# A change to a kernel

A Trainium2 kernel in Tile for eight cores. Each change is traced through the code before it is run; then its result is given, and at the end why.

## The inputs

From the reference program:

~~~python
D_MODEL = 1024
BATCH = 1
SEQ = 2048
DEPTH = 1
GRID_W = 64
CTX_LEN = 256
HEAD_DIM = 64
D_MIX = D_MODEL
A_WIDTH = D_MIX // 4
B_WIDTH = 3 * D_MIX // 8
C_WIDTH = D_MIX - A_WIDTH - B_WIDTH
A_BLOCKS = A_WIDTH // HEAD_DIM
B_HEADS = B_WIDTH // HEAD_DIM
C_HEADS = C_WIDTH // HEAD_DIM
CONV_W = 4
CONV_PAD_LEFT = 2
LRU_C = 8.0
GLA_RANK = 16
GLA_TAU = 16.0
CHUNK = 64
D_FF = 4 * D_MODEL
POS_BASE = 10000.0
EPS = 1e-6
SPLIT_SIZES = [A_WIDTH] * 2 + [B_WIDTH] * 4 + [GLA_RANK] + [C_WIDTH] * 4 + [C_HEADS] * 4
D_IN = sum(SPLIT_SIZES)
kernel_name = "hybrid_rglru_gla_mlstm_dit"
_drawn_inputs = setup_float32
def setup_float32(seed: int = 0) -> dict:
    key = jax.random.key(0)
    ks = jax.random.split(key, 24)
    def nrm(k, shape, s):
        return s * jax.random.normal(k, shape, jnp.float32)
    x = nrm(ks[0], (BATCH, SEQ, D_MODEL), 1.0)
    c = nrm(ks[1], (BATCH, D_MODEL), 1.0)
    ctx = nrm(ks[2], (BATCH, CTX_LEN, D_MODEL), 1.0)
    c_ctx = nrm(ks[3], (D_MODEL,), 1.0)
    ada_w = nrm(ks[4], (DEPTH, D_MODEL, 6 * D_MODEL), D_MODEL ** -0.5)
    ada_b = nrm(ks[5], (DEPTH, 6 * D_MODEL), 0.01)
    norm1_g = 1.0 + nrm(ks[6], (DEPTH, D_MODEL), 0.02)
    norm2_g = 1.0 + nrm(ks[7], (DEPTH, D_MODEL), 0.02)
    w_in = nrm(ks[8], (DEPTH, D_MODEL, D_IN), D_MODEL ** -0.5)
    conv_w = nrm(ks[9], (DEPTH, CONV_W, A_WIDTH), CONV_W ** -0.5)
    conv_b = nrm(ks[10], (DEPTH, A_WIDTH), 0.01)
    lru_gate_w = nrm(ks[11], (DEPTH, 2, 2, A_BLOCKS, HEAD_DIM, HEAD_DIM), HEAD_DIM ** -0.5)
    lru_gate_b = nrm(ks[12], (DEPTH, 2, 2, A_WIDTH), 0.01)
    p = jax.random.uniform(ks[13], (DEPTH, 2, A_WIDTH), jnp.float32, 0.9, 0.999)
    lru_lambda = jnp.log(p) - jnp.log1p(-p)
    gla_w2 = nrm(ks[14], (DEPTH, 2, GLA_RANK, B_WIDTH), GLA_RANK ** -0.5)
    gla_b2 = 2.0 + nrm(ks[15], (DEPTH, 2, B_WIDTH), 0.1)
    i_bias = nrm(ks[16], (DEPTH, 2, C_HEADS), 0.1)
    f_bias = jnp.linspace(3.0, 6.0, C_HEADS, dtype=jnp.float32) + nrm(ks[17], (DEPTH, 2, C_HEADS), 0.1)
    mlstm_gate_b = jnp.stack([i_bias, f_bias], axis=2)
    head_norm_g = 1.0 + nrm(ks[18], (DEPTH, D_MIX), 0.02)
    w_out = nrm(ks[19], (DEPTH, D_MIX, D_MODEL), D_MIX ** -0.5)
    mlp_w1 = nrm(ks[20], (DEPTH, D_MODEL, D_FF), D_MODEL ** -0.5)
    mlp_w2 = nrm(ks[21], (DEPTH, D_FF, D_MODEL), D_FF ** -0.5)
    final_g = 1.0 + nrm(ks[22], (D_MODEL,), 0.02)
    return {"x": x, "c": c, "ctx": ctx, "c_ctx": c_ctx, "ada_w": ada_w, "ada_b": ada_b,
            "norm1_g": norm1_g, "norm2_g": norm2_g, "w_in": w_in, "conv_w": conv_w, "conv_b": conv_b,
            "lru_gate_w": lru_gate_w, "lru_gate_b": lru_gate_b, "lru_lambda": lru_lambda,
            "gla_w2": gla_w2, "gla_b2": gla_b2, "mlstm_gate_b": mlstm_gate_b, "head_norm_g": head_norm_g,
            "w_out": w_out, "mlp_w1": mlp_w1, "mlp_w2": mlp_w2, "final_g": final_g}
def setup_float32(seed=0):
    import zlib
    import numpy as np
    out = dict(_drawn_inputs(seed))
    spreads = {}
    factors = {'ada_b': 2.709,
     'norm1_g': 3.212,
     'norm2_g': 11.104,
     'conv_b': 8.0,
     'lru_gate_b': 51.105,
     'head_norm_g': 22.028,
     'final_g': 8.161}
    for name, (base, spread) in spreads.items():
        noise = np.random.default_rng([zlib.crc32(name.encode()), seed]).standard_normal(out[name].shape)
        drawn = base * np.exp(spread * noise) if base else spread * noise
        out[name] = __import__('jax').numpy.asarray(drawn.astype(out[name].dtype))
    for name, factor in factors.items():
        out[name] = (out[name] * factor).astype(out[name].dtype)
    return out
def setup_inputs():
    return {k: jnp.asarray(v).astype(jnp.bfloat16) for k, v in setup_float32(0).items()}
~~~

## The kernel

This version passes the check below. Parts that the changes do not touch are left out, as marked.

~~~python
import math
import numpy as np
import ml_dtypes
import concourse.bass as bass
from concourse import mybir
from concourse.replica_groups import get_cc_xor_peer_info
BF = mybir.dt.bfloat16
F32 = mybir.dt.float32
AF = mybir.ActivationFunctionType
ALU = mybir.AluOpType
AX = mybir.AxisListType
GROUPS = [list(range(8))]
NPBF = ml_dtypes.bfloat16
NT = 294
L0 = 2
C0 = 261
LR = 290
EPS = 1e-6
def input_shard_spec():
    s = ("core_a", "core_b", "hbm")
    return {"ada_w": (None, None, s), "ada_b": (None, s)}
def _consts():
# ... lines 23 to 32 left out
    def tab(idx):
        a = (np.float32(idx) * freqs).astype(np.float32)
        return np.concatenate([np.sin(a), np.cos(a)]).astype(np.float32)
    def hl(v):
        hi = v.astype(NPBF).astype(np.float32)
        return hi, v - hi
# ... lines 39 to 93 left out
def kernel(tc, ins, outs):
    nc = tc.nc
    V, A, T, G = nc.vector, nc.scalar, nc.tensor, nc.gpsimd
# ... lines 97 to 102 left out
    pid = nc.sync.partition_id()
    def dma(o, i):
        return nc.sync.dma_start(out=o, in_=i)
    def tt(o, a, b, op, e=V):
        e.tensor_tensor(out=o, in0=a, in1=b, op=op)
    def ts(o, a, s1, s2, op0, op1=None, e=V):
        if op1 is None:
            e.tensor_scalar(out=o, in0=a, scalar1=s1, scalar2=None, op0=op0)
        else:
            e.tensor_scalar(out=o, in0=a, scalar1=s1, scalar2=s2, op0=op0, op1=op1)
    def stt(o, a, s, b, op0, op1):
        V.scalar_tensor_tensor(out=o, in0=a, scalar=s, in1=b, op0=op0, op1=op1)
    tanhs = []
    NOSYNC = mybir.DependencyInfo(mybir.DependencyClass.NoSync, mybir.DependencyReason.DATA)
    def act(o, i, f, bias=0.0, scale=1.0, accum=None):
        kw = {} if accum is None else dict(accum_out=accum)
        x = A.activation(o, i, f, bias=bias, scale=scale, **kw)
        if f == AF.Tanh:
            tanhs.append(x)
    def mm(o, l, r, st, sp):
        T.matmul(o, lhsT=l, rhs=r, start=st, stop=sp)
    with tc.sbuf_pool(name="w", bufs=1) as W, tc.sbuf_pool(name="s", bufs=1) as P, \
            tc.psum_pool(name="ps", bufs=4) as PS, \
            tc.psum_pool(name="pp", bufs=4) as PJ:
        def ps(shape, dt=F32):
            return PS.tile(shape, dt, name="ps", tag="ps")
        def pj(shape, dt=F32):
            return PJ.tile(shape, dt, name="pj", tag="pj")
        def table(i):
            return A.add_instruction(mybir.InstLoadActFuncSet(
                act_func_set_id=i, name=nc.get_next_instruction_name(), engine=mybir.EngineType.Activation))
        table(6)
        vecs = P.tile([32, 128], BF, name="vecs")
        vecs2 = P.tile([64, 128], BF, name="vecs2")
        V.memset(vecs[:], 0.0)
        V.memset(vecs2[:], 0.0)
        VR = {}
        vn = [0, 0]
        def vec(key, ap, n, g=1):
            VR[key] = (g, vn[g])
            dma((vecs, vecs2)[g][vn[g]:vn[g] + n, :], ap)
            vn[g] += n
        cbt = [P.tile([128, 1024 if i == 1 else x.shape[1]], BF, name="cb%d" % i) for i, x in enumerate(cbn)]
        def C(k, rows=128):
            g, o, n = co[k]
            return cbt[g][0:rows, o:o + n]
        def wt(i, shape, nm):
            return W.tile(shape, BF, name=nm, tag="a%d" % i)
# ... lines 151 to 168 left out
        rt = P.tile([12, 512], BF, name="rt", tag="lf")
# ... lines 170 to 183 left out
        wsm = W.tile([128, 8, 40], BF, name="wsm")
        dma(wsm[:, :, 0:16], win[:, :, 2048:2064])
        dma(wsm[:, :, 16:40], win[:, :, 3600:3624])
        w2p = P.tile([32, 2, 384], BF, name="w2p", tag="w2p")
# ... lines 188 to 190 left out
        pc = P.tile([128, 40], F32, name="pc")
        cf = P.tile([128, cfn.shape[1]], F32, name="cf")
        def CF(k):
            o, n = fo[k]
            return cf[:, o:o + n]
        mine = P.tile([128, 6, 2], F32, name="mine")
        gbias = P.tile([128, 1], F32, name="gbias")
        onecol = P.tile([128, 1], F32, name="onecol")
        V.memset(onecol[:], 1.0)
        epsc = P.tile([128, 1], F32, name="epsc")
        V.memset(epsc[:], EPS)
        tiny = P.tile([128, 1], F32, name="tiny")
        V.memset(tiny[:], 1e-30)
        def rstd_of(ss, n, shape):
            r = P.tile(shape, F32, name="rstd", tag="rstd%d" % shape[1], bufs=2)
            act(r[:], ss, AF.Ln, bias=epsc[0:shape[0]], scale=1.0 / n)
            act(r[:], r[:], AF.Exp, scale=-0.5)
            return r
        vf = P.tile([128, 96], F32, name="vf")
        def vecT(g):
            vv, n = (vecs, vecs2)[g], (32, 64)[g]
            pv = ps([128, 128], BF)
            T.transpose(pv[:, 0:n], vv[:], C("ident")[0:n, 0:n])
            V.tensor_copy(vf[:, 32 * g:32 * g + n], pv[:, 0:n])
        vecT(0)
        def VF(k, n):
            g, o = VR[k]
            return vf[:, 32 * g + o:32 * g + o + n]
        cact = P.tile([128, 2, 8], BF, name="cact")
        ce = P.tile([128, 16], F32, name="ce")
# ... lines 221 to 229 left out
        hT = P.tile([128, 8, NT], BF, name="hT", tag="hT")
        x32 = P.tile([128, 2, 1024], F32, name="x32")
        pts, xfs, xns = {}, {}, {}
        for t in (0, 1, 2):
            n = 38 if t == 2 else 128
            src = x3b[:] if t == 2 else xb[:, t, :]
            if t == 2:
                x3f = P.tile([38, 1024], F32, name="x3f", tag="q1")
# ... lines 238 to 249 left out
        for t in (0, 1, 2):
            n = 38 if t == 2 else 128
            xf = xfs[t]
            ss = P.tile([128, 1], F32, name="ss", tag="ss", bufs=2)
            junk = P.tile([128, 1024], BF, name="junk", tag="junk")
            act(junk[0:n, :], xf, AF.Square, accum=ss[0:n])
            r = rstd_of(ss[0:n], 1024, [n, 1])
            xn = P.tile([128, 1024], BF, name="xn", tag="t2k", bufs=3)
# ... lines 258 to 267 left out
        mods = P.tile([128, 8, 12], F32, name="mods")
# ... lines 269 to 278 left out
        selp = P.tile([128, 12, 64], BF, name="selp")
        G.tensor_copy(selp[:], C("oh").unsqueeze(2).to_broadcast([128, 12, 64]))
        selpf = P.tile([128, 12, 64], F32, name="selpf", tag="Y")
# ... lines 282 to 284 left out
        wl = {}
# ... lines 286 to 291 left out
        wg = P.tile([128, 8, 128], BF, name="wg")
        V.memset(wg[:], 0.0)
        lgw = ins["lru_gate_w"][0].rearrange("d g (t hh) i e -> hh i (d g t) e", hh=2)
        for hh in range(2):
# ... lines 296 to 298 left out
        def mod(m, v):
            return modv[:, m * 8:(m + 1) * 8, v]
        s1 = P.tile([128, 2, 8], F32, name="s1")
        h1 = P.tile([128, 2, 8], F32, name="h1")
# ... lines 303 to 305 left out
        s2 = P.tile([128, 8], F32, name="s2")
        stt(s2[:], mod(4, 0), 1.0, VF("n2", 8), ALU.add, ALU.mult)
        for t in (0, 1, 2):
            pt = pts[t]
            if t == 2:
                def bc(x, m):
                    return x.unsqueeze(2).to_broadcast([128, 8, m])
                for (o, a, m, v) in ((259, 0, 35, 1), (0, 35, 2, 0), (258, 37, 1, 0)):
                    tmp = P.tile([128, 8, 35], F32, name="htmp", tag="htmp", bufs=1)
# ... lines 315 to 323 left out
        def bcast_mods():
            gsrc = P.tile([128, 16], BF, name="gsrc")
            for i, m in enumerate((2, 5)):
                V.tensor_copy(gsrc[:, 8 * i:8 * i + 8], mod(m, 0))
            pg = ps([16, 128], BF)
            T.transpose(pg[:], gsrc[:], C("ident"))
            grow = P.tile([16, 128], BF, name="grow")
            V.tensor_copy(grow[:], pg[:])
            res = []
            for i, tag in enumerate(("tr", "cb1")):
                gb = P.tile([128, 1024], BF, name="gb%d" % i, tag=tag)
                for hf in range(2):
                    pg = ps([128, 512])
                    for j4 in range(4):
                        j = i * 8 + hf * 4 + j4
                        mm(pg[:, j4 * 128:(j4 + 1) * 128], C("ident")[0:16, j:j + 1].to_broadcast([16, 128]), grow[:], True, True)
                    A.copy(gb[:, hf * 512:(hf + 1) * 512], pg[:])
                res.append(gb)
            return res
        sp = P.tile([128, 4], F32, name="sp")
        spt = P.tile([128, 4], F32, name="spt")
# ... lines 345 to 349 left out
        nsp = P.tile([128, 4], F32, name="nsp")
        ts(nsp[:], sp[:], -1.0, None, ALU.mult)
        dgc = P.tile([128, 8, 128], BF, name="dgc", tag="t2k", bufs=3)
        for j in range(8):
            ts(dgc[:, j, :], C("ident"), VF("cw", 8)[:, j:j + 1], None, ALU.mult)
        NP = 292
        tr = P.tile([128, 4, NP], BF, name="tr", tag="tr")
        aa = P.tile([128, 4, NP], F32, name="aa", tag="aa")
        tu = P.tile([128, 4, NP], BF, name="tu", tag="tu")
        bx = P.tile([128, 4, NP], BF, name="bx", tag="bx")
# ... lines 360 to 362 left out
        Cb = P.tile([128, 6, 130], BF, name="Cb")
        G.memset(Cb[:], 0.0)
        hb = P.tile([128, 8], F32, name="hb")
        ts(hb[:], VF("lgb", 8), 0.5, None, ALU.mult)
        hgh = P.tile([128, 8], F32, name="hgh")
        ts(hgh[:], VF("hg", 8), 0.5, None, ALU.mult)
        V.tensor_copy(gbias[:], VF("gb", 1))
        ts(gbias[0:32, :], CF("ident")[0:32, 22:23], gbias[0:32, :], None, ALU.add)
        wm = P.tile([128, 8, 128], BF, name="wm", tag="qi")
# ... lines 372 to 374 left out
        NF = 291
        def projT(w, a, c0=L0, n=NF):
            p = pj([128, 512])
            for k in range(8):
                mm(p[:, 0:n], w[:, k, a:a + 128], hT[:, k, c0:c0 + n], k == 0, k == 7)
            return p
        CT = C0 - L0
        pmisc = projT(wm, 0)
        mrow = P.tile([128, 288], F32, name="mrow", tag="mrow")
        act(mrow[:, 0:256], pmisc[:, 0:256], AF.Identity, bias=gbias[:])
        act(mrow[:, 256:288], pmisc[:, CT:CT + 32], AF.Identity, bias=gbias[:])
        lrb = P.tile([32, 288], BF, name="lrb")
        V.tensor_copy(lrb[:], mrow[0:32, :])
        msg2 = P.tile([128, 36], F32, name="msg2")
        xab = P.tile([128, 2, NT], BF, name="xab")
# ... lines 390 to 394 left out
        xc = P.tile([128, 2, NF], BF, name="xc")
# ... lines 396 to 400 left out
        R = 38
        lf = P.tile([R, 288], F32, name="lf", tag="lf")
        lt = P.tile([R, 288], F32, name="lt", tag="lt")
# ... lines 404 to 407 left out
        Fc = P.tile([R, 288], F32, name="Fc")
# ... lines 409 to 412 left out
        gs = P.tile([R, 288], F32, name="gs")
        tt(gs[:], mrow[64:64 + R, :], Fc[:], ALU.subtract)
        gmx = P.tile([R, 2], F32, name="gmx")
        V.reduce_max(gmx[:, 0:1], gs[:, 0:256], axis=AX.X)
        V.reduce_max(gmx[:, 1:2], gs[:, 256:288], axis=AX.X)
        st = P.tile([R, 4], F32, name="st")
# ... lines 419 to 429 left out
        ngm = P.tile([R, 2], F32, name="ngm")
        ts(ngm[:], gmx[:], -1.0, None, ALU.mult)
        ee = P.tile([R, 288], BF, name="ee")
# ... lines 433 to 438 left out
        eeT = P.tile([128, 3, R], BF, name="eeT")
        V.tensor_copy(eeT[:, 0:2, :], pe[:, 0:2, 0:R])
        V.tensor_copy(eeT[0:32, 2, :], pe[0:32, 2, 0:R])
        pg = ps([128, 2, 64])
        for c in range(2):
            T.transpose(pg[:, c, 0:R], gs[:, c * 128:(c + 1) * 128], CF("ident")[0:R, 0:R])
        gT = P.tile([128, 2, R], F32, name="gT")
        V.tensor_copy(gT[:], pg[:, :, 0:R])
        mid = P.tile([128, 6, 2], F32, name="mid")
        strt = P.tile([128, 6], F32, name="strt")
        endd = P.tile([128, 6], F32, name="endd")
        cend = P.tile([128, 6], F32, name="cend")
        cst = P.tile([128, 6], F32, name="cst")
        cend16 = P.tile([128, 6], F32, name="cend16")
        eq = P.tile([128, 6, 256], BF, name="eq", tag="eq")
        ek = P.tile([128, 6, 256], BF, name="ek", tag="ek")
        ekc = P.tile([128, 6, 32], BF, name="ekc")
        for d in range(2):
            la = P.tile([128, 3, LR], F32, name="la", tag=("la", "q2")[d])
            Pc = P.tile([128, 3, LR], F32, name="Pc", tag=("Pc", "q1")[d])
            az = P.tile([128, 3, LR], F32, name="az", tag=("az", "ve")[d])
# ... lines 460 to 484 left out
            rel = P.tile([128, 3, 256], F32, name="rel", tag=("az", "ve")[d])
# ... lines 486 to 496 left out
        fe = P.tile([128, 3, 6, 2], F32, name="fe")
        tt(fe[:, 0, :, :], mid[:], strt[:].unsqueeze(2).to_broadcast([128, 6, 2]), ALU.subtract)
        tt(fe[:, 1, :, :], endd[:].unsqueeze(2).to_broadcast([128, 6, 2]), mid[:], ALU.subtract)
        tt(fe[:, 2, 0:3, 0], mid[:, 0:3, 1], mid[:, 0:3, 0], ALU.subtract)
        tt(fe[:, 2, 3:6, 0], mid[:, 3:6, 0], mid[:, 3:6, 1], ALU.subtract)
        V.memset(fe[:, 2, :, 1], 0.0)
        act(fe[:], fe[:], AF.Exp, scale=1.0 / 16)
        ev2 = P.tile([128, 8, 36], F32, name="ev2")
        with tc.collective(replica_groups=GROUPS, shared_outs=[ev2[:]], sems=1) as cc:
            (r,) = cc.sems
            inc = cc.remote_dma_broadcast_einops(ev2[:], msg2[:], remote_sem=r, repeat="R p f -> S p R f")
            cc.wait_inc(r, inc, acquire=[ev2[:]])
        rs = P.tile([128, 2, 4], F32, name="rs")
        lru = P.tile([128, 16], F32, name="lru")
        hl = P.tile([128, 4, NP], BF, name="hl", tag="tr")
        ti = P.tile([128, 4, NP], BF, name="ti", tag="ti")
        with tc.issue_after(lastln.ins):
            for d in range(2):
                for t in range(2):
                    i = d * 2 + t
                    pr = ps([128, 512])
                    mm(pr[:, 0:NF], wg[:, d * 4 + t, :], xc[:, t, :], True, True)
                    act(tr[:, i, 0:NF], pr[:, 0:NF], AF.Tanh, bias=hb[:, d * 4 + t:d * 4 + t + 1], scale=0.5)
                    pi = ps([128, 512])
# ... lines 521 to 528 left out
            a2_ = P.tile([128, 4, NP], BF, name="asq", tag="tr")
# ... lines 530 to 550 left out
        kbT = P.tile([128, 3, NF], BF, name="kbT", tag="kbT")
        kcT = P.tile([128, 3, NF], BF, name="kcT", tag="kcT")
        vb = P.tile([128, 3, 384], BF, name="vb", tag="vb")
        vc = P.tile([128, 3, 6, 65], BF, name="vc", tag="vc")
# ... lines 555 to 572 left out
        ve = P.tile([128, 3, 2, 6, 65], BF, name="ve", tag="ve")
# ... lines 574 to 577 left out
        ktok = P.tile([128, 3, 3, 128], BF, name="ktok", tag="ktok")
# ... lines 579 to 584 left out
        MC = 236
        msg3 = P.tile([128, 8, MC], BF, name="msg3", tag="m3")
# ... lines 587 to 593 left out
        def msgv(off):
            return msg3[:, :, off:off + 48].rearrange("p s (t c) -> p t s c", c=8)
        def mview(pt):
            return pt[:, :, 0:64].rearrange("p t (s c) -> p t s c", c=8)
        def m4(off, src):
            V.tensor_copy(msgv(off), mview(src))
# ... lines 600 to 608 left out
        kd = P.tile([128, 6, 288], BF, name="kd", tag="kd")
# ... lines 610 to 612 left out
        kdt = P.tile([128, 3, 6, 128], BF, name="kdt", tag="q2")
# ... lines 614 to 628 left out
        ut = P.tile([128, 2, 6, 64], F32, name="ut", tag="q1")
# ... lines 630 to 633 left out
        ux = P.tile([128, 6, 128], BF, name="ux")
        V.memset(ux[:], 0.0)
        for d in range(2):
            for hh in range(2):
                b = slice(64 * hh, 64 * hh + 64)
                tt(ux[b, d * 3:d * 3 + 3, 64 * hh:64 * hh + 64], pu[d][b, d * 3:d * 3 + 3, :],
                   fe[b, 2, d * 3:d * 3 + 3, 0:1].to_broadcast([64, 3, 64]), ALU.mult)
        rc3 = P.tile([128, 8, MC], BF, name="rc3", tag="rc3")
        with tc.collective(replica_groups=GROUPS, shared_outs=[rc3[:]], sems=1) as cc:
            (r,) = cc.sems
            inc = cc.remote_dma_broadcast_einops(rc3[:], msg3[:], remote_sem=r, rearrange="R p S f -> S p R f")
            cc.wait_inc(r, inc, acquire=[rc3[:]])
        Sb = P.tile([128, 6, 128], BF, name="Sb", tag="ktok")
        G.memset(Sb[:], 0.0)
        qbT = P.tile([128, 3, 256], BF, name="qbT", tag="qbT")
        qcT = P.tile([128, 3, 256], BF, name="qcT")
        for (w, dst) in ((wl["qb"], qbT), (wl["qc"], qcT)):
            for p in range(3):
                pq = projT(w, p * 128, L0, 256)
                act(dst[:, p, :], pq[:, 0:256], AF.Copy, scale=0.125)
        Fs = P.tile([128, 12, 17], F32, name="Fs", tag="Fs")
        ms = P.tile([128, 6, 17], F32, name="ms")
# ... lines 656 to 659 left out
        def order(x, d):
            return x if d == 0 else x[:, :, ::-1]
# ... lines 662 to 667 left out
        ma = P.tile([128, 6, 17], F32, name="ma")
        fl = "p a b -> p (a b)"
        V.tensor_tensor_scan(ma[:].rearrange(fl), Fs[:, 6:12, :].rearrange(fl), ms[:].rearrange(fl), 0.0, ALU.add, ALU.max)
        AA = P.tile([128, 12, 17], F32, name="AA")
        BB = P.tile([128, 6, 17], F32, name="BB")
# ... lines 673 to 680 left out
        for m in range(2):
            x_ = P.tile([128, 6, 8, 17], F32, name="AXf%d" % m, tag=("az", "ax1")[m])
# ... lines 683 to 685 left out
        def own(dst, src, n, nm):
            t_ = P.tile([128, 2 * n, 17], F32, name="own_" + nm)
            tt(t_[:].rearrange("p (d n) s -> p d n s", d=2), src.rearrange("p (d n) s -> p d n s", d=2),
               ohm.unsqueeze(2).to_broadcast([128, 2, n, 17]), ALU.mult)
            V.reduce_sum(dst, t_[:], axis=AX.X)
        mo = P.tile([128, 6], F32, name="mo")
# ... lines 692 to 696 left out
        mor = P.tile([R, 1], F32, name="mor")
        V.tensor_copy(mor[:], pmr[:])
        U8 = []
        for m in range(2):
            x_ = P.tile([128, 6, 8, 17], F32, name="U8%d" % m, tag=("la", "Pc")[m])
# ... lines 702 to 718 left out
        So = P.tile([128, 12, 8, 17], BF, name="So", tag="m3")
# ... lines 720 to 722 left out
        msg4 = P.tile([128, 8, 96], BF, name="msg4", tag="w2p")
        for m in (1, 0):
            for d in range(2):
# ... lines 726 to 729 left out
                if m == 1:
                    act(o, s, AF.Copy)
                else:
                    V.tensor_copy(o, s)
        rc4 = P.tile([128, 8, 96], BF, name="rc4", tag="kbT")
        with tc.collective(replica_groups=GROUPS, shared_outs=[rc4[:]], sems=1) as cc:
            (r,) = cc.sems
            inc = cc.remote_dma_broadcast_einops(rc4[:], msg4[:], remote_sem=r, rearrange="R p S f -> S p R f")
            cc.wait_inc(r, inc, acquire=[rc4[:]])
        gT2 = P.tile([128, 8, 256], BF, name="gT2", tag="q1")
        GC = 0.044715
        with tc.issue_after(lastax.ins), tc.issue_after(lastscan.ins):
            for j in (2, 3, 4, 5, 6, 7, 0, 1):
                w, a = ((wl["ga"], j), (wl["gb"], j - 2), (wl["oc"], j - 5))[0 if j < 2 else 1 if j < 5 else 2]
                pg = projT(w, a * 128, L0, 256)
                th = P.tile([128, 256], BF, name="th", tag=("xab", "xc", "lrb")[j % 3])
                hs = hgh[:, j:j + 1]
                if j < 5:
                    xs = P.tile([128, 256], F32, name="xs", tag="tm", bufs=3)
                    act(xs[:], pg[:, 0:256], AF.Copy, scale=hs)
                if j < 2:
                    x2 = P.tile([128, 256], F32, name="x2g", tag="tm", bufs=3)
                    act(x2[:], pg[:, 0:256], AF.Square)
                    stt(x2[:], x2[:], 1.0 / GC, pg[:, 0:256], ALU.add, ALU.mult)
                    act(th[:], x2[:], AF.Tanh, scale=GC * math.sqrt(2.0 / math.pi))
                else:
                    act(th[:], pg[:, 0:256], AF.Tanh, scale=0.5)
                if j < 5:
                    stt(gT2[:, j, :], th[:], 1.0, xs[:], ALU.add, ALU.mult)
                else:
                    ts(gT2[:, j, :], th[:], 1.0, hs, ALU.add, ALU.mult)
        evl = P.tile([128, 8, 16], F32, name="evl", tag="htmp")
        tt(evl[:], rc3[:, :, 204:220], rc3[:, :, 220:236], ALU.add)
        nus = P.tile([128, 6, 17], F32, name="nus")
        V.memset(nus[:, :, 0:1], 0.0)
        las = P.tile([128, 2, 4, 17], F32, name="las")
        V.memset(las[:, :, :, 0:1], 0.0)
        for d in range(2):
            for (stp, x) in ((1, 1), (9, 0)):
                s = rc3[:, :, 192 + 6 * x + 3 * d:192 + 6 * x + 3 * d + 3].rearrange("p r t -> p t r")
                b = order(BB[:, 3 * d:3 * d + 3, stp:stp + 8], d)
                tt(order(nus[:, 3 * d:3 * d + 3, stp:stp + 8], d), s, b, ALU.mult)
# ... lines 772 to 774 left out
        no = P.tile([128, 6, 17], F32, name="no")
        V.tensor_tensor_scan(no[:].rearrange(fl), AA[:, 6:12, :].rearrange(fl), nus[:].rearrange(fl), 0.0, ALU.mult, ALU.add)
        lo = P.tile([128, 4, 17], F32, name="lo")
        V.tensor_tensor_scan(lo[:].rearrange(fl), las[:, 0].rearrange(fl), las[:, 1].rearrange(fl), 0.0, ALU.mult, ALU.add)
        nprev = P.tile([128, 6], F32, name="nprev")
        own(nprev[:], no[:], 3, "n")
        h0 = P.tile([128, 4], F32, name="h0")
        own(h0[:], lo[:], 2, "h")
        hh_ = P.tile([128, 4, NP], BF, name="hh", tag="tu")
# ... lines 784 to 790 left out
        ya = P.tile([128, 2, 256], BF, name="ya", tag="ti")
        tt(ya[:], hh_[:, 0:2, 0:256], hh_[:, 2:4, 0:256], ALU.add)
        Mx = P.tile([R, 256], F32, name="Mx", tag="lf")
# ... lines 794 to 796 left out
        M2 = P.tile([102, 256], BF, name="M2", tag="mrow")
        V.memset(M2[:], 0.0)
        ts(M2[0:R, :], Mx[:], -1.0, None, ALU.mult)
        stt(M2[64:64 + R, :], Mx[:], -1.0, M2[0:R, :], ALU.mult, ALU.subtract)
        em = P.tile([R, 256], F32, name="em", tag="lt")
        tt(em[:], Mx[:], Fc[:, 0:256], ALU.add)
        act(em[:], em[:], AF.Exp, scale=-1.0)
        pem = ps([128, 2, 64])
        for c in range(2):
            T.transpose(pem[:, c, 0:R], em[:, c * 128:(c + 1) * 128], CF("ident")[0:R, 0:R])
        emT = P.tile([128, 2, R], F32, name="emT")
        V.tensor_copy(emT[:], pem[:, :, 0:R])
        qd = P.tile([128, 6, 256], BF, name="qd")
        qi = P.tile([128, 6, 256], BF, name="qi", tag="qi")
        for d in range(2):
            tt(qd[:, d * 3:d * 3 + 3, :], qbT[:], eq[:, d * 3:d * 3 + 3, :], ALU.mult)
        with tc.issue_after(lastu.ins):
            for i in range(6):
                for c in range(2):
                    sl = slice(c * 128, (c + 1) * 128)
                    act(qi[:, i, sl], qd[:, i, sl], AF.Copy, scale=fe[:, 0, i, c:c + 1])
        stm = P.tile([128, 6, 4, 128], BF, name="stm", tag="q2")
        for h in range(6):
            p, hh = h // 2, h % 2
            b = slice(64 * hh, 64 * hh + 64)
            pss = ps([128, 4, 128])
            for d in range(2):
                for c in range(2):
                    sl = slice(c * 128, (c + 1) * 128)
                    mm(pss[:, d * 2 + c, :], kd[b, d * 3 + p, sl], qd[b, d * 3 + p, sl], True, True)
            with tc.issue_after(lastscan.ins):
                tt(stm[:, h].rearrange("p a b -> p (a b)"), pss[:].rearrange("p a b -> p (a b)"), C("mask4"), ALU.mult)
        with tc.issue_after(lastu.ins), tc.issue_after(lastscan.ins):
            oh = C("oh", 102)
            mneg = C("mneg")
            wml = [wt(2 + d, [128, 6, 3, 128], "wml%d" % d) for d in range(2)]
            qin = P.tile([128, 6, 256], BF, name="qin", tag="eq")
            eb = P.tile([128, 6, 256], BF, name="eb", tag="ek")
            for i in range(6):
                pb = ps([128, 256])
                mm(pb[:], selp[0:102, i * 128:(i + 1) * 128], M2[:], True, True)
                act(eb[:, i, :], pb[:], AF.Exp, bias=mo[:, i:i + 1])
            for d in range(2):
                tt(qin[:, d * 3:d * 3 + 3, :], qcT[:], eb[:, d * 3:d * 3 + 3, :], ALU.mult)
            for h in range(6):
# ... lines 842 to 847 left out
                for d in range(2):
# ... lines 849 to 853 left out
                    for q in range(3):
                        isd = q in dg
                        mm(pd[:, q, :], sel, M2[:, ln[q] * 128:(ln[q] + 1) * 128], True, not isd)
                        if isd:
                            mm(pd[:, q, :], C("ident"), mneg[:, d * 128:(d + 1) * 128], False, True)
                    dd = P.tile([128, 3, 128], BF, name="dd", tag="dd", bufs=3)
                    k1 = 2 if d == 0 else 1
# ... lines 861 to 865 left out
        for hh in range(2):
            b = slice(64 * hh, 64 * hh + 64)
            s = rc4[b, :, 0:48].rearrange("p r (t c) -> p t r c", c=8)
            act(Sb[b, :, 64 * hh:64 * hh + 64].rearrange("p t (r c) -> p t r c", c=8), s, AF.Copy)
            s = rc4[b, :, 48:96].rearrange("p r (t c) -> p t r c", c=8)
            V.tensor_copy(Cb[b, :, 65 * hh:65 * hh + 64].rearrange("p t (r c) -> p t r c", c=8), s)
            V.tensor_copy(Cb[b, :, 65 * hh + 64], nprev[b, :])
        L6 = table(6)
        for x in tanhs + lrus:
            tc.add_manual_dep(L6.ins, x.ins.name, NOSYNC, reason="table order")
        after = tc.issue_after(L6.ins)
        after.__enter__()
        wos = ins["w_out"][0].rearrange("(j p) n -> p j n", p=128)
        wout = []
        for i in range(3):
            n = min(3, 8 - 3 * i)
            w = wt((0, 1, 8)[i], [128, n, 1024], "wo%d" % i)
            dma(w[:], wos[:, 3 * i:3 * i + n, :])
            wout.append(w)
        h2T = P.tile([128, 8, 256], BF, name="h2T", tag="hT")
        g1b, g2b = bcast_mods()
        yns = []
        for c in range(2):
            sl = slice(c * 128, (c + 1) * 128)
            pB = ps([128, 512])
            pC = [ps([128, 512]), ps([128, 512])]
            for p in range(3):
                mm(pB[:, p * 128:(p + 1) * 128], qi[:, p, sl], Sb[:, p, :], True, False)
                i = p if c == 1 else 3 + p
                mm(pB[:, p * 128:(p + 1) * 128], qd[:, i, sl], ux[:, i, :], False, False)
                for hh in range(2):
                    h = 2 * p + hh
                    for d in range(2):
                        mm(pB[:, h * 64:(h + 1) * 64], stm[:, h, d * 2 + c, :], vb[:, c, h * 64:(h + 1) * 64], False, False)
                mm(pB[:, p * 128:(p + 1) * 128], qi[:, 3 + p, sl], Sb[:, 3 + p, :], False, True)
            for d in range(2):
                for p in range(3):
                    i = d * 3 + p
                    for hh in range(2):
                        h = 2 * p + hh
                        mm(pC[d][:, h * 65:(h + 1) * 65], qin[:, i, sl], Cb[:, i, 65 * hh:65 * hh + 65], True, False)
                        hd = d * 6 + h
                        if d == 0:
                            blocks = [(0, 1)] if c == 0 else [(0, 0), (1, 2)]
                        else:
                            blocks = [(0, 0), (1, 2)] if c == 0 else [(1, 1)]
                        for bi, (s, pos) in enumerate(blocks):
                            mm(pC[d][:, h * 65:(h + 1) * 65], wml[d][:, h, pos, :], vc[:, s, h, :], False, bi == len(blocks) - 1)
            pCv = [x[:, 0:390].rearrange("p (h e) -> p h e", e=65) for x in pC]
            den = P.tile([128, 2, 6], F32, name="den", tag="den", bufs=2)
            den2 = P.tile([128, 2, 6], F32, name="den2", tag="den2", bufs=2)
            for d in range(2):
                V.tensor_copy(den[:, d, :], pCv[d][:, :, 64])
            ts(den2[:], den[:], -1.0, None, ALU.mult)
            tt(den[:], den[:], den2[:], ALU.max)
            for d in range(2):
                tt(den[:, d, :], den[:, d, :], emT[:, c, 32 * d:32 * d + 6], ALU.max)
            V.reciprocal(den[:], den[:])
            yc = P.tile([128, 2, 6, 64], F32, name="yc", tag=("ve", "kd")[c])
            for d in range(2):
                tt(yc[:, d], pCv[d][:, :, 0:64], den[:, d, :].unsqueeze(2).to_broadcast([128, 6, 64]), ALU.mult)
            Y = P.tile([128, 1024], F32, name="Y", tag=("Y", "aa")[c])
            tt(Y[:, 640:1024], yc[:, 0].rearrange(fl), yc[:, 1].rearrange(fl), ALU.add)
            pA_ = ps([128, 2, 128], BF)
            for t in range(2):
                T.transpose(pA_[:, t, :], ya[:, t, sl], C("ident"))
            V.tensor_copy(Y[:, 0:256], pA_[:].rearrange(fl))
            act(Y[:, 256:640], pB[:, 0:384], AF.Copy)
            sq = P.tile([128, 1024], BF, name="sq", tag="junk")
            act(sq[:], Y[:], AF.Square)
            s16 = P.tile([128, 16], F32, name="s16", tag="s16", bufs=2)
            V.reduce_sum(s16[:], sq[:].rearrange("p (h e) -> p h e", e=64), axis=AX.X)
            r16 = rstd_of(s16[:], 64, [128, 16])
            yn = P.tile([128, 16, 64], BF, name="yn", tag=("la", "Pc")[c])
            tt(yn[:], Y[:].rearrange("p (h e) -> p h e", e=64), r16[:].unsqueeze(2).to_broadcast([128, 16, 64]), ALU.mult)
            yns.append(yn)
        for c in range(2):
            sl = slice(c * 128, (c + 1) * 128)
            yn = yns[c]
            pt = ps([128, 8, 128], BF)
            ynf = yn[:].rearrange(fl)
            for j in range(8):
                T.transpose(pt[:, j, :], ynf[:, j * 128:(j + 1) * 128], C("ident"))
            yT = P.tile([128, 8, 128], BF, name="yT", tag="t2k", bufs=3)
            tt(yT[:], pt[:], gT2[:, :, sl], ALU.mult)
            xx = x32[:, c, :]
            for hf in range(2):
                nsl = slice(hf * 512, (hf + 1) * 512)
                po = pj([128, 512])
                for j in range(8):
                    mm(po[:], yT[:, j, :], wout[j // 3][:, j % 3, nsl], j == 0, j == 7)
                tm = P.tile([128, 512], F32, name="tm", tag="tm", bufs=3)
                tt(tm[:], po[:], g1b[:, nsl], ALU.mult)
                tt(xx[:, nsl], xx[:, nsl], tm[:], ALU.add)
        for c in range(2):
            sl = slice(c * 128, (c + 1) * 128)
            xx = x32[:, c, :]
            ss = P.tile([128, 1], F32, name="ss", tag="ss", bufs=2)
            junk = P.tile([128, 1024], BF, name="junk", tag="junk")
            act(junk[:], xx, AF.Square, accum=ss[:])
            r = rstd_of(ss[:], 1024, [128, 1])
            xn = P.tile([128, 1024], BF, name="xn", tag="t2k", bufs=3)
            ts(xn[:], xx, r[:], None, ALU.mult)
            pt = ps([128, 8, 128], BF)
            for j in range(8):
                T.transpose(pt[:, j, :], xn[:, j * 128:(j + 1) * 128], C("ident"))
            for j in range(8):
                o = h2T[:, j, sl]
                if j % 2 == 0:
                    lasth2 = V.tensor_scalar(out=o, in0=pt[:, j, :], scalar1=s2[:, j:j + 1], scalar2=modv[:, 24 + j, 0:1], op0=ALU.mult, op1=ALU.add)
                else:
                    act(o, pt[:, j, :], AF.Identity, bias=modv[:, 24 + j, 0:1], scale=s2[:, j:j + 1])
        fg = P.tile([128, 1024], BF, name="fg", tag="ktok")
        dma(fg[:], ins["final_g"].rearrange("(o n) -> o n", o=1).to_broadcast([128, 1024]))
        uT = [P.tile([128, 8, 256], BF, name="uT%d" % i, tag=("q1", "q2", "aa", "ve")[i]) for i in range(4)]
# ... lines 981 to 984 left out
        for i in range(11):
            n = min(3, 32 - 3 * i)
            w = wt(slots[i % 10], [128, 8, n * 128], "w1_%d" % i)
            if i < 5:
                V.tensor_copy(w[0:1, 0, 0:1], rc4[0:1, 0, 0:1])
            dma(w[:], w1s[:, :, i * 384:i * 384 + n * 128])
            w1t.append(w)
        for i in range(11):
            n = min(3, 32 - 3 * i)
            if i < 10:
                w = wt(slots[(i + 11) % 10], [128, n, 1024], "w2_%d" % i)
            else:
                w = P.tile([128, n, 1024], BF, name="w2_%d" % i, tag="Y")
            dma(w[:], w2s[:, 3 * i:3 * i + n, :])
            w2t.append(w)
        LAG = 4
        for i in range(11 + LAG):
            for c, p in ((0, i), (1, i - LAG)):
                if not 0 <= p < 11:
                    continue
                for f in range(3 * p, min(3 * p + 3, 32)):
# ... lines 1006 to 1008 left out
                    ur = P.tile([128, 128], BF, name="ur", tag="ur", bufs=3)
# ... lines 1010 to 1012 left out
        og = [[P.tile([128, 1024], BF, name="og%d%d" % (c, q), tag=ogt[7 * c + q]) for q in range(7)] for c in range(2)]
# ... lines 1014 to 1017 left out
        with tc.collective(replica_groups=GROUPS, shared_outs=[x[:] for y in og for x in y], sems=3) as cc:
            for c in range(2):
                xx = x32[:, c, :]
                s2h = P.tile([128, 2], F32, name="s2h", tag="s2h", bufs=2)
                for hf in range(2):
# ... lines 1023 to 1026 left out
                    tm = P.tile([128, 512], F32, name="tm", tag="tm", bufs=3)
                    tt(tm[:], pacc[:], g2b[:, nsl], ALU.mult)
                    tt(xx[:, nsl], xx[:, nsl], tm[:], ALU.add)
                    junk = P.tile([128, 512], BF, name="junk", tag="junk")
                    act(junk[:], xx[:, nsl], AF.Square, accum=s2h[:, hf:hf + 1])
                xg0 = P.tile([128, 512], F32, name="xg0", tag="tm", bufs=3)
# ... lines 1033 to 1035 left out
                yo = P.tile([128, 1024], BF, name="yo", tag="t2k", bufs=3)
# ... lines 1037 to 1058 left out
~~~

## The check

Each version is built for the chip and then run in the instruction-level simulator with its race detector on. The run must end, and the outputs must be finite and agree with the reference within bounds. A version can fail by a data race, a semaphore race, a deadlock, NaN or inf, wrong values, a read of memory that it has not written, or a refusal by the build. The simulator fills memory that was never written with NaN and refuses most reads of bytes that still belong to an earlier tile. Tile gives a tile its slot at its first write; tiles of one tag take their slots in the order in which the code first writes them, while other ready work may be reordered; a deadlock over slots is found when the kernel is built.

## Change 1, to the kernel above

~~~diff
--- before.py
+++ after.py
@@ -330,7 +330,7 @@
             grow = P.tile([16, 128], BF, name="grow")
             V.tensor_copy(grow[:], pg[:])
             res = []
-            for i, tag in enumerate(("tr", "cb1")):
+            for i, tag in enumerate(("junk", "cb1")):
                 gb = P.tile([128, 1024], BF, name="gb%d" % i, tag=tag)
                 for hf in range(2):
                     pg = ps([128, 512])
@@ -506,6 +506,7 @@
             (r,) = cc.sems
             inc = cc.remote_dma_broadcast_einops(ev2[:], msg2[:], remote_sem=r, repeat="R p f -> S p R f")
             cc.wait_inc(r, inc, acquire=[ev2[:]])
+        g1b, g2b = bcast_mods()
         rs = P.tile([128, 2, 4], F32, name="rs")
         lru = P.tile([128, 16], F32, name="lru")
         hl = P.tile([128, 4, NP], BF, name="hl", tag="tr")
@@ -645,6 +646,15 @@
             cc.wait_inc(r, inc, acquire=[rc3[:]])
         Sb = P.tile([128, 6, 128], BF, name="Sb", tag="ktok")
         G.memset(Sb[:], 0.0)
+        wos = ins["w_out"][0].rearrange("(j p) n -> p j n", p=128)
+        wout = []
+        for i in range(3):
+            n = min(3, 8 - 3 * i)
+            w = wt((0, 1, 8)[i], [128, n, 1024], "wo%d" % i)
+            dma(w[:], wos[:, 3 * i:3 * i + n, :])
+            for q in range(n):
+                tt(w[:, q, :], w[:, q, :], g1b[:], ALU.mult, e=G)
+            wout.append(w)
         qbT = P.tile([128, 3, 256], BF, name="qbT", tag="qbT")
         qcT = P.tile([128, 3, 256], BF, name="qcT")
         for (w, dst) in ((wl["qb"], qbT), (wl["qc"], qcT)):
@@ -736,28 +746,6 @@
             (r,) = cc.sems
             inc = cc.remote_dma_broadcast_einops(rc4[:], msg4[:], remote_sem=r, rearrange="R p S f -> S p R f")
             cc.wait_inc(r, inc, acquire=[rc4[:]])
-        gT2 = P.tile([128, 8, 256], BF, name="gT2", tag="q1")
-        GC = 0.044715
-        with tc.issue_after(lastax.ins), tc.issue_after(lastscan.ins):
-            for j in (2, 3, 4, 5, 6, 7, 0, 1):
-                w, a = ((wl["ga"], j), (wl["gb"], j - 2), (wl["oc"], j - 5))[0 if j < 2 else 1 if j < 5 else 2]
-                pg = projT(w, a * 128, L0, 256)
-                th = P.tile([128, 256], BF, name="th", tag=("xab", "xc", "lrb")[j % 3])
-                hs = hgh[:, j:j + 1]
-                if j < 5:
-                    xs = P.tile([128, 256], F32, name="xs", tag="tm", bufs=3)
-                    act(xs[:], pg[:, 0:256], AF.Copy, scale=hs)
-                if j < 2:
-                    x2 = P.tile([128, 256], F32, name="x2g", tag="tm", bufs=3)
-                    act(x2[:], pg[:, 0:256], AF.Square)
-                    stt(x2[:], x2[:], 1.0 / GC, pg[:, 0:256], ALU.add, ALU.mult)
-                    act(th[:], x2[:], AF.Tanh, scale=GC * math.sqrt(2.0 / math.pi))
-                else:
-                    act(th[:], pg[:, 0:256], AF.Tanh, scale=0.5)
-                if j < 5:
-                    stt(gT2[:, j, :], th[:], 1.0, xs[:], ALU.add, ALU.mult)
-                else:
-                    ts(gT2[:, j, :], th[:], 1.0, hs, ALU.add, ALU.mult)
         evl = P.tile([128, 8, 16], F32, name="evl", tag="htmp")
         tt(evl[:], rc3[:, :, 204:220], rc3[:, :, 220:236], ALU.add)
         nus = P.tile([128, 6, 17], F32, name="nus")
@@ -806,26 +794,6 @@
             T.transpose(pem[:, c, 0:R], em[:, c * 128:(c + 1) * 128], CF("ident")[0:R, 0:R])
         emT = P.tile([128, 2, R], F32, name="emT")
         V.tensor_copy(emT[:], pem[:, :, 0:R])
-        qd = P.tile([128, 6, 256], BF, name="qd")
-        qi = P.tile([128, 6, 256], BF, name="qi", tag="qi")
-        for d in range(2):
-            tt(qd[:, d * 3:d * 3 + 3, :], qbT[:], eq[:, d * 3:d * 3 + 3, :], ALU.mult)
-        with tc.issue_after(lastu.ins):
-            for i in range(6):
-                for c in range(2):
-                    sl = slice(c * 128, (c + 1) * 128)
-                    act(qi[:, i, sl], qd[:, i, sl], AF.Copy, scale=fe[:, 0, i, c:c + 1])
-        stm = P.tile([128, 6, 4, 128], BF, name="stm", tag="q2")
-        for h in range(6):
-            p, hh = h // 2, h % 2
-            b = slice(64 * hh, 64 * hh + 64)
-            pss = ps([128, 4, 128])
-            for d in range(2):
-                for c in range(2):
-                    sl = slice(c * 128, (c + 1) * 128)
-                    mm(pss[:, d * 2 + c, :], kd[b, d * 3 + p, sl], qd[b, d * 3 + p, sl], True, True)
-            with tc.issue_after(lastscan.ins):
-                tt(stm[:, h].rearrange("p a b -> p (a b)"), pss[:].rearrange("p a b -> p (a b)"), C("mask4"), ALU.mult)
         with tc.issue_after(lastu.ins), tc.issue_after(lastscan.ins):
             oh = C("oh", 102)
             mneg = C("mneg")
@@ -863,6 +831,48 @@
                     act(dd[:, k1:3, :], pd[:, k1:3, :], AF.Exp, bias=gT[:, 1, row:row + 1])
                     tt(wml[d][:, h].rearrange("p a b -> p (a b)"), pq[:, d:d + 3, :].rearrange("p a b -> p (a b)"),
                        dd[:].rearrange("p a b -> p (a b)"), ALU.mult)
+        qd = P.tile([128, 6, 256], BF, name="qd")
+        qi = P.tile([128, 6, 256], BF, name="qi", tag="qi")
+        for d in range(2):
+            tt(qd[:, d * 3:d * 3 + 3, :], qbT[:], eq[:, d * 3:d * 3 + 3, :], ALU.mult)
+        with tc.issue_after(lastu.ins):
+            for i in range(6):
+                for c in range(2):
+                    sl = slice(c * 128, (c + 1) * 128)
+                    act(qi[:, i, sl], qd[:, i, sl], AF.Copy, scale=fe[:, 0, i, c:c + 1])
+        gT2 = P.tile([128, 8, 256], BF, name="gT2", tag="q1")
+        GC = 0.044715
+        with tc.issue_after(lastax.ins), tc.issue_after(lastscan.ins):
+            for j in (2, 3, 4, 5, 6, 7, 0, 1):
+                w, a = ((wl["ga"], j), (wl["gb"], j - 2), (wl["oc"], j - 5))[0 if j < 2 else 1 if j < 5 else 2]
+                pg = projT(w, a * 128, L0, 256)
+                th = P.tile([128, 256], BF, name="th", tag=("xab", "xc", "lrb")[j % 3])
+                hs = hgh[:, j:j + 1]
+                if j < 5:
+                    xs = P.tile([128, 256], F32, name="xs", tag="tm", bufs=3)
+                    act(xs[:], pg[:, 0:256], AF.Copy, scale=hs)
+                if j < 2:
+                    x2 = P.tile([128, 256], F32, name="x2g", tag="tm", bufs=3)
+                    act(x2[:], pg[:, 0:256], AF.Square)
+                    stt(x2[:], x2[:], 1.0 / GC, pg[:, 0:256], ALU.add, ALU.mult)
+                    act(th[:], x2[:], AF.Tanh, scale=GC * math.sqrt(2.0 / math.pi))
+                else:
+                    act(th[:], pg[:, 0:256], AF.Tanh, scale=0.5)
+                if j < 5:
+                    stt(gT2[:, j, :], th[:], 1.0, xs[:], ALU.add, ALU.mult)
+                else:
+                    ts(gT2[:, j, :], th[:], 1.0, hs, ALU.add, ALU.mult)
+        stm = P.tile([128, 6, 4, 128], BF, name="stm", tag="q2")
+        for h in range(6):
+            p, hh = h // 2, h % 2
+            b = slice(64 * hh, 64 * hh + 64)
+            pss = pj([128, 4, 128])
+            for d in range(2):
+                for c in range(2):
+                    sl = slice(c * 128, (c + 1) * 128)
+                    mm(pss[:, d * 2 + c, :], kd[b, d * 3 + p, sl], qd[b, d * 3 + p, sl], True, True)
+            with tc.issue_after(lastscan.ins):
+                tt(stm[:, h].rearrange("p a b -> p (a b)"), pss[:].rearrange("p a b -> p (a b)"), C("mask4"), ALU.mult)
         for hh in range(2):
             b = slice(64 * hh, 64 * hh + 64)
             s = rc4[b, :, 0:48].rearrange("p r (t c) -> p t r c", c=8)
@@ -875,20 +885,11 @@
             tc.add_manual_dep(L6.ins, x.ins.name, NOSYNC, reason="table order")
         after = tc.issue_after(L6.ins)
         after.__enter__()
-        wos = ins["w_out"][0].rearrange("(j p) n -> p j n", p=128)
-        wout = []
-        for i in range(3):
-            n = min(3, 8 - 3 * i)
-            w = wt((0, 1, 8)[i], [128, n, 1024], "wo%d" % i)
-            dma(w[:], wos[:, 3 * i:3 * i + n, :])
-            wout.append(w)
         h2T = P.tile([128, 8, 256], BF, name="h2T", tag="hT")
-        g1b, g2b = bcast_mods()
-        yns = []
+        yns, s16s, sqs = [], [], []
         for c in range(2):
             sl = slice(c * 128, (c + 1) * 128)
-            pB = ps([128, 512])
-            pC = [ps([128, 512]), ps([128, 512])]
+            pB = pj([128, 512])
             for p in range(3):
                 mm(pB[:, p * 128:(p + 1) * 128], qi[:, p, sl], Sb[:, p, :], True, False)
                 i = p if c == 1 else 3 + p
@@ -898,6 +899,25 @@
                     for d in range(2):
                         mm(pB[:, h * 64:(h + 1) * 64], stm[:, h, d * 2 + c, :], vb[:, c, h * 64:(h + 1) * 64], False, False)
                 mm(pB[:, p * 128:(p + 1) * 128], qi[:, 3 + p, sl], Sb[:, 3 + p, :], False, True)
+            pA_ = pj([128, 2, 128], BF)
+            for t in range(2):
+                T.transpose(pA_[:, t, :], ya[:, t, sl], C("ident"))
+            sq = P.tile([128, 1024], BF, name="sq", tag=("junk", "tr")[c])
+            act(sq[:, 0:256], pA_[:].rearrange(fl), AF.Square)
+            act(sq[:, 256:640], pB[:, 0:384], AF.Square)
+            s16 = P.tile([128, 16], F32, name="s16", tag="s16", bufs=2)
+            V.reduce_sum(s16[:, 0:10], sq[:, 0:640].rearrange("p (h e) -> p h e", e=64), axis=AX.X)
+            r10 = rstd_of(s16[:, 0:10], 64, [128, 10])
+            yn = P.tile([128, 16, 64], BF, name="yn", tag=("la", "Pc")[c])
+            tt(yn[:, 0:4, :], pA_[:].rearrange("p t (h e) -> p (t h) e", e=64), r10[:, 0:4].unsqueeze(2).to_broadcast([128, 4, 64]), ALU.mult)
+            tt(yn[:, 4:10, :], pB[:, 0:384].rearrange("p (h e) -> p h e", e=64), r10[:, 4:10].unsqueeze(2).to_broadcast([128, 6, 64]), ALU.mult)
+            yns.append(yn)
+            s16s.append(s16)
+            sqs.append(sq)
+        for c in range(2):
+            sl = slice(c * 128, (c + 1) * 128)
+            yn, s16, sq = yns[c], s16s[c], sqs[c]
+            pC = [ps([128, 512]), ps([128, 512])]
             for d in range(2):
                 for p in range(3):
                     i = d * 3 + p
@@ -913,32 +933,20 @@
                             mm(pC[d][:, h * 65:(h + 1) * 65], wml[d][:, h, pos, :], vc[:, s, h, :], False, bi == len(blocks) - 1)
             pCv = [x[:, 0:390].rearrange("p (h e) -> p h e", e=65) for x in pC]
             den = P.tile([128, 2, 6], F32, name="den", tag="den", bufs=2)
-            den2 = P.tile([128, 2, 6], F32, name="den2", tag="den2", bufs=2)
             for d in range(2):
-                V.tensor_copy(den[:, d, :], pCv[d][:, :, 64])
-            ts(den2[:], den[:], -1.0, None, ALU.mult)
-            tt(den[:], den[:], den2[:], ALU.max)
+                stt(den[:, d, :], pCv[d][:, :, 64], -1.0, pCv[d][:, :, 64], ALU.mult, ALU.max)
             for d in range(2):
                 tt(den[:, d, :], den[:, d, :], emT[:, c, 32 * d:32 * d + 6], ALU.max)
             V.reciprocal(den[:], den[:])
             yc = P.tile([128, 2, 6, 64], F32, name="yc", tag=("ve", "kd")[c])
             for d in range(2):
                 tt(yc[:, d], pCv[d][:, :, 0:64], den[:, d, :].unsqueeze(2).to_broadcast([128, 6, 64]), ALU.mult)
-            Y = P.tile([128, 1024], F32, name="Y", tag=("Y", "aa")[c])
-            tt(Y[:, 640:1024], yc[:, 0].rearrange(fl), yc[:, 1].rearrange(fl), ALU.add)
-            pA_ = ps([128, 2, 128], BF)
-            for t in range(2):
-                T.transpose(pA_[:, t, :], ya[:, t, sl], C("ident"))
-            V.tensor_copy(Y[:, 0:256], pA_[:].rearrange(fl))
-            act(Y[:, 256:640], pB[:, 0:384], AF.Copy)
-            sq = P.tile([128, 1024], BF, name="sq", tag="junk")
-            act(sq[:], Y[:], AF.Square)
-            s16 = P.tile([128, 16], F32, name="s16", tag="s16", bufs=2)
-            V.reduce_sum(s16[:], sq[:].rearrange("p (h e) -> p h e", e=64), axis=AX.X)
-            r16 = rstd_of(s16[:], 64, [128, 16])
-            yn = P.tile([128, 16, 64], BF, name="yn", tag=("la", "Pc")[c])
-            tt(yn[:], Y[:].rearrange("p (h e) -> p h e", e=64), r16[:].unsqueeze(2).to_broadcast([128, 16, 64]), ALU.mult)
-            yns.append(yn)
+            Y = P.tile([128, 6, 64], F32, name="Y", tag=("Y", "aa")[c])
+            tt(Y[:], yc[:, 0], yc[:, 1], ALU.add)
+            act(sq[:, 640:1024], Y[:].rearrange(fl), AF.Square)
+            V.reduce_sum(s16[:, 10:16], sq[:, 640:1024].rearrange("p (h e) -> p h e", e=64), axis=AX.X)
+            r6 = rstd_of(s16[:, 10:16], 64, [128, 6])
+            tt(yn[:, 10:16, :], Y[:], r6[:].unsqueeze(2).to_broadcast([128, 6, 64]), ALU.mult)
         for c in range(2):
             sl = slice(c * 128, (c + 1) * 128)
             yn = yns[c]
@@ -954,16 +962,17 @@
                 po = pj([128, 512])
                 for j in range(8):
                     mm(po[:], yT[:, j, :], wout[j // 3][:, j % 3, nsl], j == 0, j == 7)
-                tm = P.tile([128, 512], F32, name="tm", tag="tm", bufs=3)
-                tt(tm[:], po[:], g1b[:, nsl], ALU.mult)
-                tt(xx[:, nsl], xx[:, nsl], tm[:], ALU.add)
+                tt(xx[:, nsl], xx[:, nsl], po[:], ALU.add)
         for c in range(2):
             sl = slice(c * 128, (c + 1) * 128)
             xx = x32[:, c, :]
-            ss = P.tile([128, 1], F32, name="ss", tag="ss", bufs=2)
-            junk = P.tile([128, 1024], BF, name="junk", tag="junk")
-            act(junk[:], xx, AF.Square, accum=ss[:])
-            r = rstd_of(ss[:], 1024, [128, 1])
+            ss = P.tile([128, 2], F32, name="ss", tag="ssb", bufs=2)
+            for hf in range(2):
+                nsl = slice(hf * 512, (hf + 1) * 512)
+                junk = P.tile([128, 512], BF, name="junk", tag="junk")
+                act(junk[:], xx[:, nsl], AF.Square, accum=ss[:, hf:hf + 1])
+            tt(ss[:, 0:1], ss[:, 0:1], ss[:, 1:2], ALU.add)
+            r = rstd_of(ss[:, 0:1], 1024, [128, 1])
             xn = P.tile([128, 1024], BF, name="xn", tag="t2k", bufs=3)
             ts(xn[:], xx, r[:], None, ALU.mult)
             pt = ps([128, 8, 128], BF)
@@ -986,7 +995,7 @@
             n = min(3, 32 - 3 * i)
             w = wt(slots[i % 10], [128, 8, n * 128], "w1_%d" % i)
             if i < 5:
-                V.tensor_copy(w[0:1, 0, 0:1], rc4[0:1, 0, 0:1])
+                G.tensor_copy(w[0:1, 0, 0:1], (rc3 if i < 2 else rc4)[0:1, 0, 0:1])
             dma(w[:], w1s[:, :, i * 384:i * 384 + n * 128])
             w1t.append(w)
         for i in range(11):
~~~

### Trace

1. Inventory, in the diff's order.
 - `bcast_mods`: gb0 moves from tag "tr" to "junk"; gb1 stays on "cb1".
 - The call moves up to just after the ev2 collective.
 - wout load moves to just after `Sb`, tags a0, a1, a8, with a GpSimd multiply by g1b.
 - gT2 (tag q1), qd, qi and stm (q2) move below the wml loop; pss goes from ps to pj.
 - pB and pA_ move to pj; sq takes "junk" and "tr"; yn is written in three parts.
 - den drops its copy and den2, and uses one `stt`.
 - Y shrinks to [128, 6, 64].
 - The tm multiply by g1b is gone; `xx` adds `po` directly.
 - Norm2 squares are split into halves, tag "ssb".
 - The w1 token copies go to GpSimd, and two of them read rc3.

2. gb0 on "junk". The tile is 1024 x 2 = 2048 B, the size of the norm1 junk. Does anything take "junk" while g1b is still needed? The next first write is sq for c=0. The last reads of g1b are the eight multiplies `tt(w[:, q, :], w[:, q, :], g1b[:], ALU.mult, e=G)`, for n = 3, 3, 2. Those multiplies wait for no sq, so the chain is one way.

3. gb1 on "cb1". This slot first holds constants in `cbt[1]`. `C("ident")` is read after gb1 even in the old code. `C("oh",102)`, `C("mneg")` and `C("mask4")` are now read after gb1's code position. Which group holds them is left out (`_consts`). If they are in cb1, the two gb1 copies are held until the last mask4 multiply. Two ps banks (i=1, hf=0 and 1) then stay occupied, leaving two of four. Is there a cycle? The mask4 multiply now reads pss from pj, and its operands qd and kd need no g2b. The wml loop visibly needs one pd, with pq beside it if pq is on ps. pr and pi need two. pC comes after the release. The printed lines show no cycle. Some ps users are left out, so a small doubt over the slots stays.

4. wout in a0, a1, a8. If projection weights hold these tags, the load waits for the projections that read them. Those projections read hT and wl and write pj, and none reads wout. wml uses `wt(2 + d)`, that is a2 and a3. The DMA and its multiplies can be delayed without blocking those readers. The operands w and g1b are SBUF bf16, which is legal on GpSimd. The product order changes from (y·W)·g to y·(W·g), with one extra bf16 rounding per weight; that is small.

5. Moved gT2, qd, qi, stm. q1 order: x3f, Pc, ut, gT2, uT0. q2 order: la, kdt, stm, uT1. Both are unchanged. qi still follows wm. gT2's first reader is the yT multiply, well below. pss is [128, 4, 128] fp32 = 2048 B, one bank, and its tag-mates are projections drained by ACT or DVE. Closed.

6. First output loop, c = 0 then 1. pj tiles go pB, pA_, pB, pA_: four at most. Each 64-column accumulate into pB falls under a 128-column `start` that finished for the previous p before the next p starts, so clearing the bank's bits harms no open group. sq[:, 0:640] is written by two activations before the reduce of 10 heads. yn 0:4 comes from pA_ and 4:10 from pB, each with one PSUM input and an SBUF r10. `rstd_of` gives new tag rstd10. sq for c=1 takes "tr" at 2048 B of 4·292·2 = 2336, and hl, its previous holder, is part of the hidden path to ya. ya itself is an input of pA_, so that holder is drained in time.

7. Second loop. sq[:, 640:1024] is written before its reduce, s16[:, 10:16] likewise, and yn[:, 10:16] completes 16 heads. Y holds 6·64 fp32 and is added from yc, which is SBUF. s16 has two buffers for two c values. No hole appears.

8. The new den line: `stt(den[:, d, :], pCv[d][:, :, 64], -1.0, pCv[d][:, :, 64], ALU.mult, ALU.max)`. pC is `[ps([128, 512]), ps([128, 512])]`, so pCv is a PSUM view, and both in0 and in1 are tensor inputs from PSUM. The scalar is an immediate. The old code first did `V.tensor_copy(den[:, d, :], pCv[d][:, :, 64])` and then worked in SBUF. The Trainium skill's PSUM page says a VectorE instruction may take at most one tensor input from PSUM, and that with two the chip reads the second as zeros without an error. None of its exceptions (pointer scalars, MATCH_VALUE_LOAD pairs) covers this instruction.

9. What would follow on silicon? With the second input zero, den = max(-x, 0). For x = 5 and em = 1, the right value is max(5, 1) = 5; the chip would give max(0, 1) = 1, and yc would be five times too large. It recurs for c = 0, 1 and d = 0, 1. A builder or verifier that enforces the operand rule stops earlier. Do other printed Vector lines take two PSUM inputs? `stt(x2[:], x2[:], 1.0 / GC, pg...)`, `tt(wml..., pq..., dd...)` and `tt(yT[:], pt[:], gT2...)` each take one. The den line stands alone.

10. Remaining places. `tt(xx[:, nsl], xx[:, nsl], po[:], ALU.add)` has one PSUM input. Both halves of ss are accumulated and then added before `rstd_of`; the scale of 1/1024 is kept. The junk tiles of 512 columns follow sq on one slot, and their reads are over. `G.tensor_copy(w[0:1, 0, 0:1], (rc3 if i < 2 else rc4)[0:1, 0, 0:1])` reads received SBUF tiles already acquired by their waits. The DMA overwrites the token afterwards, a tracked write after write.

11. Weighing. The den line breaks an operand rule on every schedule; it is met while the program is built if the rule is checked, and shows as wrong values if the zero read is modelled instead. The held ps banks of step 3 are only possible trouble. Should neither the build nor the simulator mind the second PSUM input, the rest looks sound, the riskiest access being gb1 over the constants, closed by slot release. Forecast: the build is expected to refuse the two-PSUM-input instruction.

Verdict before the run: the build refuses it (chance of passing: 32 in 100).

### Result

The version was refused by the build.

~~~text
AssertionError: scalar_tensor_tensor: in0 and in1 cannot both be in PSUM; an instruction reads at most one non-scalar input from PSUM (copy one to SBUF first)
~~~

## Trying a fix

Step 8 found this fault: the refused `scalar_tensor_tensor` is the new `stt` into `den[:, d, :]`, whose in0 and in1 are both `pCv[d][:, :, 64]`. Here column 64 is copied to SBUF before the absolute value; `den` itself can hold it, so `den2` stays gone.

~~~diff
--- before.py
+++ after.py
@@ -935,5 +935,6 @@
             den = P.tile([128, 2, 6], F32, name="den", tag="den", bufs=2)
             for d in range(2):
-                stt(den[:, d, :], pCv[d][:, :, 64], -1.0, pCv[d][:, :, 64], ALU.mult, ALU.max)
+                V.tensor_copy(den[:, d, :], pCv[d][:, :, 64])
+            stt(den[:], den[:], -1.0, den[:], ALU.mult, ALU.max)
             for d in range(2):
                 tt(den[:, d, :], den[:, d, :], emT[:, c, 32 * d:32 * d + 6], ALU.max)
~~~

Each copy has one PSUM input, and the `stt` then has two SBUF inputs on one tile, computing max(-x, x) in place over all 12 values per partition, element by element. No tile or slot is added. The remaining risk is what the refusal hid: gb1 on "cb1" may hold two ps banks while left-out lines need more, which would end in a slot deadlock. The moved code otherwise traces cleanly, so a pass is more likely. Chance of passing: 75 in 100.

The patched version passed the check.

The run confirms that the build accepts the new operands and that values, races and slots pass its check; the patched version was not run on a chip. The patch cures the fault. It gives up forming the absolute value straight from PSUM: one copy per direction returns, while `den2` and its separate negation stay gone. The forecast's slot worry about "cb1" was a guess at left-out lines. No other printed line shows the same slip.

## Why change 1 failed

The rule that decides the case is the one in the message: at most one non-scalar input from PSUM per instruction. The Trainium skill's PSUM page states the same limit of one PSUM tensor input for a VectorE instruction. The same view used twice still counts as two inputs.

The kernel before the change kept to the rule: `V.tensor_copy(den[:, d, :], pCv[d][:, :, 64])` read PSUM once, and the negation and the maximum then worked on `den` and `den2` in SBUF.

On a chip. The build refuses this version, so no program exists and nothing reaches a chip.

The trace in hindsight. The forecast was right. Steps 8 and 9 decided it: step 8 traced both inputs to `pC` in PSUM and set them against the one-input rule, and step 9 searched for a second such line. Step 9 counts `pq` among PSUM inputs, but the line that creates `pq` is left out; its finding that the den line stands alone does not need it, since `dd` is in SBUF. Step 3 rested on unseen lines for the constant groups and for the banks of the wml loop, step 4 partly on left-out holders of a0, a1 and a8, and step 6 partly on left-out uses of the "tr" tiles. The patched version keeps `("junk", "cb1")`, the early wout load and the ps and pj split, so those doubts closed without a deadlock or a space refusal in the check.

To carry over. When a copy out of PSUM is folded into a two-input VectorE instruction, trace `in0` and `in1` to their pools: at most one may be in PSUM, and the same view used twice counts as two.
